# A change to a kernel

A Trainium2 kernel in Tile. Each change is traced through the code before it is run; then its result is given, and at the end why.

## The inputs

From the reference program:

~~~python
D_MODEL = 2048
BATCH = 1
SEQ = 256
DEPTH = 2
D_MIX = D_MODEL
EPS = 1e-6
SWA_HEAD_DIM = 64
SWA_HEADS = D_MIX // 2 // SWA_HEAD_DIM
SWA_KV_HEADS = 4
SWA_GROUP = SWA_HEADS // SWA_KV_HEADS
SWA_WIDTH = SWA_HEADS * SWA_HEAD_DIM
SWA_KV_WIDTH = SWA_KV_HEADS * SWA_HEAD_DIM
WINDOW = 128
ROT_DIM = SWA_HEAD_DIM // 4
ROPE_THETA = 500000.0
SG_WIDTH = D_MIX // 4
SG_GROUPS = 8
SG_GROUP_DIM = SG_WIDTH // SG_GROUPS
SG_CHUNK = 128
GLA_HEADS = 4
GLA_WIDTH = D_MIX // 4
GLA_DV = GLA_WIDTH // GLA_HEADS
GLA_DK = GLA_DV // 2
GLA_KEY_WIDTH = GLA_HEADS * GLA_DK
GLA_GATE_RANK = 16
GLA_GATE_TAU = 16.0
GLA_CHUNK = 64
IN_SIZES = (SWA_WIDTH, SWA_KV_WIDTH, SWA_KV_WIDTH,
            SG_WIDTH, SG_WIDTH,
            GLA_KEY_WIDTH, GLA_KEY_WIDTH, GLA_WIDTH,
            GLA_GATE_RANK,
            D_MIX)
IN_PROJ_WIDTH = SWA_WIDTH + 2 * SWA_KV_WIDTH + 2 * SG_WIDTH + 2 * GLA_KEY_WIDTH + GLA_WIDTH + GLA_GATE_RANK + D_MIX
CHUNK = 64
Q_BLOCK = 128
HA = 8
HB = 4
def setup_inputs(seed=0):
    out = dict(first_inputs(seed))
    for name, value in second_inputs(seed + 1).items():
        if name != "x":
            out[name + "_2"] = value
    return out
def setup_inputs(seed=0):
    import zlib
    import numpy as np
    out = dict(_drawn_inputs(seed))
    spreads = {}
    factors = {'swa_sinks': 7.861,
     'sg_ln_g': 6.328,
     'sg_ln_b': 8.0,
     'gla_b_gate': 3.141,
     'gla_norm_g': 2.973,
     'attn_norm_2': 3.655,
     'q_a_norm_2': 8.0,
     'kv_a_norm_2': 8.0,
     'lambda_q1_2': 7.929,
     'lambda_q2_2': 3.064,
     'lambda_k2_2': 3.648,
     'diff_subln_2': 5.616,
     'rel_bias_2': 7.268,
     'final_norm_2': 2.797}
    for name, (base, spread) in spreads.items():
        noise = np.random.default_rng([zlib.crc32(name.encode()), seed]).standard_normal(out[name].shape)
        drawn = base * np.exp(spread * noise) if base else spread * noise
        out[name] = __import__('jax').numpy.asarray(drawn.astype(out[name].dtype))
    for name, factor in factors.items():
        out[name] = (out[name] * factor).astype(out[name].dtype)
    return out
~~~

## The kernel

This version passes the check below. Parts that the changes do not touch are left out, as marked.

~~~python
import itertools
import math
from contextlib import ExitStack
import numpy as np
import concourse.bass as bass
import concourse.tile as tile
from concourse import mybir
from concourse._compat import with_exitstack
F32 = mybir.dt.float32
F32R = mybir.dt.float32r
I32 = mybir.dt.int32
U32 = mybir.dt.uint32
AF = mybir.ActivationFunctionType
ALU = mybir.AluOpType
AX = mybir.AxisListType
PSUM = bass.MemoryType.PSUM
ADD, SUB, MUL, MAX, MIN = ALU.add, ALU.subtract, ALU.mult, ALU.max, ALU.min
P = 128
S = 256
D = 2048
KT = D // P
DEPTH = 2
N1 = DEPTH
N2 = DEPTH
EPS = 1e-6
NEG = -1e30
DFF = 4 * D
C_ID, C_REV, C_ONE = 0, 128, 256
C_INV = 384
C_MISC = C_INV + 8
C_SWA = C_MISC + 8
C_CS = C_SWA + 256
C_LEV = C_CS + 128
C_CUM = C_LEV + 6 * 128
C_TAIL = C_CUM + 128
C_GM = C_TAIL + 128
C_MASK = C_GM + 7 * 128
C_MREV = C_MASK + 256
C_ALIBI = C_MREV + 256
C_END = C_ALIBI + 1024
# ... lines 41 to 87 left out
):
    nc = tc.nc
    V, A, PE, G = nc.vector, nc.scalar, nc.tensor, nc.gpsimd
    const = ctx.enter_context(tc.tile_pool(name="const", bufs=1))
    wp = ctx.enter_context(tc.tile_pool(name="wp", bufs=3))
    ring = ctx.enter_context(tc.tile_pool(name="ring", bufs=1))
    half = ctx.enter_context(tc.tile_pool(name="half", bufs=5))
    gacc = ctx.enter_context(tc.tile_pool(name="gacc", bufs=1))
    dr = ctx.enter_context(tc.tile_pool(name="dr", bufs=1, space=bass.MemoryType.DRAM))
    sm = ctx.enter_context(tc.tile_pool(name="sm", bufs=36))
    mm = ctx.enter_context(tc.tile_pool(name="mm", bufs=3, space=PSUM))
    aux = ctx.enter_context(tc.tile_pool(name="aux", bufs=4, space=PSUM))
    fin = ctx.enter_context(tc.tile_pool(name="fin", bufs=1, space=PSUM))
    uid = itertools.count()
    BUFS = {"act": 42, "pr": 6, "s": 4, "pT": 3, "y": 4, "k": 6}
    def tm(tag, shape=(P, 512), dt=F32):
        return ring.tile(list(shape), dt, tag=tag, bufs=BUFS[tag], name=f"{tag}{next(uid)}")
    def act_tile():
        return tm("act", (P, 2, S), F32R)
    def small(n=16):
        return sm.tile([P, 16], F32, tag="s", name=f"s{next(uid)}")[:, :n]
    def half_tile():
        return half.tile([P, S], F32, tag="h", name=f"h{next(uid)}")
    def gate_load(t, on):
        V.tensor_copy(out=t[0:1, 0:1], in_=on)
    def bank(pool=None, shape=(P, 512)):
        pool = pool or aux
        return pool.tile(list(shape), F32, tag="b", name=f"b{next(uid)}")
    C_RES = C_SWA
    cs = const.tile([P, C_RES], F32, name="cs")
# ... lines 118 to 122 left out
    junk = const.tile([P, 512], mybir.dt.bfloat16, name="junk")
    X = [[None] * 4 for _ in range(2)]
    def x_load(src, on=None):
        for n in range(4):
            for t in range(2):
                X[t][n] = tm("act")
                if on is not None:
                    gate_load(X[t][n], on)
                nc.sync.dma_start(out=X[t][n], in_=src[t * P:(t + 1) * P, n * 512:(n + 1) * 512])
    fm = const.tile([P, 3 * P], F32, name="fm")
    fmap = {}
    def fm_load(g, parts):
        st = tm("y")
        n = 0
        for names, ap in parts:
            r = ap.shape[0]
            (nc.sync if g == 0 else nc.gpsimd).dma_start(out=st[n:n + r, :P], in_=ap)
            for i, name in enumerate(names):
                fmap[name] = g * P + n + i * (r // len(names))
            n += r
        pb = bank()
        PE.transpose(pb[:, :n], st[:n, :P], ident[:n, :n])
        V.tensor_copy(out=fm[:, g * P:g * P + n], in_=pb[:, :n])
    def both(name, ap):
        return [(name, l) for l in range(DEPTH)], ap.rearrange("l (r p) -> (l r) p", p=P)
    fm_load(0, [(["c"], c.rearrange("l (r p) -> (l r) p", p=P))])
    def fill_fm():
        fm_load(1, [both("bmod", b_mod), both("gpre", g_pre)])
        fm_load(2, [both("gpost", g_post), both("an", attn_norm_2), both("mn", mlp_norm_2), both("qn", q_a_norm_2),
                    both("kvn", kv_a_norm_2)])
    def fv(name, k0=0, n=1):
        o = fmap[name] + k0
        return fm[:, o:o + n]
    sc = const.tile([P, KT], F32, name="sc")
    A.activation(out=sc, in_=fv("c", 0, KT), func=AF.Silu)
    sink_bc = const.tile([P, DEPTH, 16], F32, name="sink_bc")
    def gain_row(ap):
        o = const.tile([P, P], F32, tag="gain", name=f"gain{next(uid)}")
        nc.sync.dma_start(out=o, in_=ap.partition_broadcast(P))
        return o
    sgb = const.tile([P, DEPTH, 8], F32, name="sgb")
    def fill_vectors():
        nc.gpsimd.dma_start(out=sink_bc, in_=swa_sinks.partition_broadcast(P))
        for l in range(DEPTH):
            st = tm("y")
            nc.gpsimd.dma_start(out=st[:8, :P], in_=sg_b[l])
            pb = bank()
            PE.transpose(pb[:, :8], st[:8, :P], ident[:8, :8])
            V.tensor_copy(out=sgb[:, l, :], in_=pb[:, :8])
    lam_init = [0.8 - 0.6 * math.exp(-0.3 * l) for l in range(DEPTH)]
    neglam = const.tile([P, DEPTH], F32, name="neglam")
    def fill_lambda():
        lt = tm("y", (P, 4, DEPTH, 64))
        for i, v in enumerate((lambda_q1_2, lambda_k1_2, lambda_q2_2, lambda_k2_2)):
            nc.gpsimd.dma_start(out=lt[:, i], in_=v.partition_broadcast(P))
        lp = tm("y", (P, 2, DEPTH, 64))
        for i in range(2):
            V.tensor_tensor(out=lp[:, i], in0=lt[:, 2 * i], in1=lt[:, 2 * i + 1], op=MUL)
        ls = small(4)
        V.tensor_reduce(out=ls.rearrange("p (i l) -> p i l", i=2), in_=lp, axis=AX.X, op=ADD)
        le = small(4)
        A.activation(out=le, in_=ls, func=AF.Exp)
        V.tensor_tensor(out=neglam, in0=le[:, 2:4], in1=le[:, 0:2], op=SUB)
        for l in range(DEPTH):
            V.tensor_scalar(out=neglam[:, l:l + 1], in0=neglam[:, l:l + 1], scalar1=-lam_init[l],
                            scalar2=None, op0=ADD)
    def copy(eng, out, in_):
        if eng is A:
            A.copy(out=out, in_=in_)
        else:
            V.tensor_copy(out=out, in_=in_)
    def rstd(ss, n, width):
        a = small(width)
        V.tensor_scalar(out=a, in0=ss, scalar1=1.0 / n, scalar2=EPS, op0=MUL, op1=ADD)
        r = small(width)
        G.tensor_tensor(out=r, in0=a, in1=neghalf.to_broadcast([P, width]), op=ALU.pow)
        return r
    def put(dst, ps, scale=None):
        hi, lo = dst[:, 0, :], dst[:, 1, :]
        if scale is None:
            A.copy(out=hi, in_=ps)
            V.tensor_tensor(out=lo, in0=ps, in1=hi.bitcast(F32), op=SUB)
        else:
            A.activation(out=hi, in_=ps, func=AF.Copy, scale=scale)
            V.scalar_tensor_tensor(out=lo, in0=ps, scalar=scale, in1=hi.bitcast(F32), op0=MUL, op1=SUB)
    def put_sb(dst, full):
        hi, lo = dst[:, 0, :], dst[:, 1, :]
        A.copy(out=hi, in_=full)
        V.tensor_tensor(out=lo, in0=full, in1=hi.bitcast(F32), op=SUB)
    def raw_tile(tag="raw"):
        return wp.tile([P, 1024], F32, tag=tag, bufs={"raw": 5, "rawm": 2}[tag], name=f"{tag}{next(uid)}")
    def split(src, n):
        hi = wp.tile([P, 1024], F32R, tag="hi", name=f"hi{next(uid)}")
        lo = wp.tile([P, 1024], F32R, tag="lo", name=f"lo{next(uid)}")
        A.copy(out=hi[:, :n], in_=src)
        V.tensor_tensor(out=lo[:, :n], in0=src, in1=hi[:, :n].bitcast(F32), op=SUB)
        return hi, lo
    def w_unit(w, k0, n0, n):
        for k in range(k0, k0 + 4, 2):
            raw = raw_tile()
            nc.sync.dma_start(
                out=raw[:, :2 * n].rearrange("p (k n) -> p k n", k=2),
                in_=w[k * P:(k + 2) * P, n0:n0 + n].rearrange("(k p) n -> p k n", p=P))
            hi, lo = split(raw[:, :2 * n], 2 * n)
            yield (k, [(hi[:, j * n:(j + 1) * n], lo[:, j * n:(j + 1) * n]) for j in range(2)])
    def three(ps, xa, xb, wh, wl, first, last):
        PE.matmul(ps, lhsT=xa, rhs=wh, start=first, stop=False)
        PE.matmul(ps, lhsT=xa, rhs=wl, start=False, stop=False)
        PE.matmul(ps, lhsT=xb, rhs=wh, start=False, stop=last)
    bg = {"work": iter(()), "rate": 0.0, "due": 0.0}
    def background(gens, rate):
        bg.update(work=itertools.chain(*gens), rate=rate, due=0.0)
    def pump():
        bg["due"] += bg["rate"]
        while bg["due"] >= 1.0:
            bg["due"] -= 1.0
            next(bg["work"], None)
    def drain():
        for _ in bg["work"]:
            pass
    def gemm_chunk(w, xT, units, n0, n, after_unit=None):
        ps = [bank(mm) for _ in range(2)]
        for k0 in units:
            for kk, pairs in w_unit(w, k0, n0, n):
                for j, (wh, wl) in enumerate(pairs):
                    for t in range(2):
                        a = xT[kk + j]
                        three(ps[t][:, :n], a[:, 0, t * P:(t + 1) * P], a[:, 1, t * P:(t + 1) * P],
                              wh, wl, kk + j == units[0], kk + j == units[-1] + 3)
            if after_unit:
                after_unit()
        return [p[:, :n] for p in ps]
    def gemm(w, xT, units, chunks, evict, after_unit=None):
        for ci, (n0, n) in enumerate(chunks):
            ps = gemm_chunk(w, xT, units, n0, n, after_unit)
            for t in range(2):
                evict(ci, t, ps[t])
# ... lines 260 to 276 left out
    def turn(srcs, eng, m=None, tag="k"):
        pb = bank()
        for j, a in enumerate(srcs):
            if m is None:
                PE.transpose(pb[:, j * P:(j + 1) * P], a, ident)
            else:
                PE.matmul(pb[:, j * P:(j + 1) * P], lhsT=a, rhs=m, start=True, stop=True)
        o = tm(tag)
        copy(eng, o[:, :len(srcs) * P], pb[:, :len(srcs) * P])
        return o
    def y_turn(dst, ytm):
        for jj in range(0, 4, 2):
            pb = bank(shape=(P, 2, S))
            for j in range(2):
                for t in range(2):
                    PE.transpose(pb[:, j, t * P:(t + 1) * P], ytm[t][:, (jj + j) * P:(jj + j + 1) * P], ident)
            for j in range(2):
                put(dst[jj + j], pb[:, j, :])
    ssx = {}
    def x_done(t, n):
        if n == 0:
            ssx[t] = small(4)
        j = junk
        A.activation(out=j, in_=X[t][n], func=AF.Square, accum_out=ssx[t][:, n:n + 1])
    def x_rstd(t):
        a = small(1)
        V.tensor_reduce(out=a, in_=ssx[t], axis=AX.X, op=ADD)
        return rstd(a, D, 1)
    rope = const.tile([P, 2, 2, 16], F32, name="rope")
    def pieces(v):
        o, rest = [], v
        for _ in range(2):
            e = math.floor(math.log2(rest))
            q = math.floor(rest / 2.0 ** (e - 11)) * 2.0 ** (e - 11)
            o.append(q)
            rest -= q
        return o + [float(np.float32(rest))]
    magic = 1.5 * 2.0 ** 23
    def nearest(src, period):
        k = small(16)
        V.tensor_scalar(out=k, in0=src, scalar1=1.0 / period, scalar2=magic, op0=MUL, op1=ADD)
        V.tensor_scalar(out=k, in0=k, scalar1=-magic, scalar2=None, op0=ADD)
        return k
    def take(src, k, piece):
        V.scalar_tensor_tensor(out=src, in0=k, scalar=-piece, in1=src, op0=MUL, op1=ADD)
    def fill_rope():
        pi_ = tm("y", (2, P), I32)
        nc.gpsimd.dma_start(out=pi_, in_=positions.rearrange("o (t p) -> (o t) p", p=P))
        pf = tm("y", (2, P), F32)
        V.tensor_copy(out=pf, in_=pi_)
        pb = bank()
        PE.transpose(pb[:, :2], pf, ident[:2, :2])
        ps2 = small(2)
        V.tensor_copy(out=ps2, in_=pb[:, :2])
        ang = small(16)
        for t in range(2):
            V.tensor_scalar(out=ang[:, 8 * t:8 * t + 8], in0=cs[:, C_INV:C_INV + 8], scalar1=ps2[:, t:t + 1],
                            scalar2=None, op0=MUL)
        big, two = pieces(2048 * math.pi), pieces(2 * math.pi)
        k1 = nearest(ang, 2048 * math.pi)
        take(ang, k1, big[0])
        take(ang, k1, big[1])
        k2 = nearest(ang, 2 * math.pi)
        take(ang, k2, two[0])
        take(ang, k2, two[1])
        take(ang, k1, big[2])
        take(ang, k2, two[2])
        k3 = nearest(ang, 2 * math.pi)
        for q in two:
            take(ang, k3, q)
        lim = 3.1415925
        V.tensor_scalar(out=ang, in0=ang, scalar1=lim, scalar2=-lim, op0=MIN, op1=MAX)
        sn = small(16)
        A.activation(out=sn, in_=ang, func=AF.Sin)
        ab = small(16)
        V.scalar_tensor_tensor(out=ab, in0=ang, scalar=-1.0, in1=ang, op0=MUL, op1=MAX)
        V.tensor_scalar(out=ab, in0=ab, scalar1=-1.0, scalar2=math.pi / 2, op0=MUL, op1=ADD)
        cn = small(16)
        A.activation(out=cn, in_=ab, func=AF.Sin)
        for t in range(2):
            for j in range(2):
                V.tensor_copy(out=rope[:, t, 0, 8 * j:8 * j + 8], in_=cn[:, 8 * t:8 * t + 8])
            V.tensor_scalar(out=rope[:, t, 1, 0:8], in0=sn[:, 8 * t:8 * t + 8], scalar1=-1.0, scalar2=None, op0=MUL)
            V.tensor_copy(out=rope[:, t, 1, 8:16], in_=sn[:, 8 * t:8 * t + 8])
    def rotate(buf, nh, cos2, sin2, hf):
        m1 = half_tile() if nh * 2 * hf <= S else tm("s")
        m2 = half_tile() if nh * 2 * hf <= S else tm("y")
        a = m1[:, :nh * 2 * hf].rearrange("p (h d) -> p h d", h=nh)
        b = m2[:, :nh * 2 * hf].rearrange("p (h d) -> p h d", h=nh)
        V.tensor_tensor(out=a, in0=buf, in1=cos2.unsqueeze(1).to_broadcast([P, nh, 2 * hf]), op=MUL)
        V.tensor_tensor(out=b[:, :, :hf], in0=buf[:, :, hf:],
                        in1=sin2[:, :hf].unsqueeze(1).to_broadcast([P, nh, hf]), op=MUL)
        V.tensor_tensor(out=b[:, :, hf:], in0=buf[:, :, :hf],
                        in1=sin2[:, hf:].unsqueeze(1).to_broadcast([P, nh, hf]), op=MUL)
        V.tensor_tensor(out=buf, in0=a, in1=b, op=ADD)
    mod = {}
    def gemv(l, part, k0, nk, eng, tag):
        if (l, part) not in mod:
            mod[l, part] = const.tile([P, KT], F32, name=f"mod{l}_{part}")
# ... lines 376 to 379 left out
        acc = gacc.tile([P, 1024], F32, tag="gacc", name=f"gacc{next(uid)}")[:, :n]
        for u in range(0, KT, per):
# ... lines 382 to 391 left out
            if u + per == KT:
# ... lines 393 to 397 left out
                if part == 1:
                    V.scalar_tensor_tensor(out=o, in0=o, scalar=1.0, in1=fv(("gpre", l), k0, nk), op0=ADD, op1=MUL)
                elif part == 2:
                    V.tensor_tensor(out=o, in0=o, in1=fv(("gpost", l), k0, nk), op=MUL)
            yield
# ... lines 403 to 444 left out
    def gla(l, qk, vg, cg, zs, yT):
# ... lines 446 to 451 left out
        gate_up = half.tile([17, S], F32, tag="h", name=f"gate_up{l}")
# ... lines 453 to 479 left out
        def decay(lv):
            eb = bank()
            for t in range(2):
                for hp in range(2):
                    PE.matmul(eb[:, blocks[2 * t + hp]], lhsT=la[:, t, hp * P:(hp + 1) * P],
                              rhs=gc[lv // 4][:, (lv % 4) * P:(lv % 4 + 1) * P], start=True, stop=True)
            e = tm("s", (P, 516))[:, :512]
            A.activation(out=e, in_=eb, func=AF.Exp)
            return e
# ... lines 489 to 522 left out
        for c_ in range(3):
            t, ci = divmod(c_, 2)
            r = slice(ci * 64, (ci + 1) * 64)
            new = half.tile([P, 2, P], F32, tag="st", bufs=3, name=f"st{next(uid)}")
# ... lines 527 to 618 left out
    def block1(l, phases, split_k, order, prepare, need_gate):
# ... lines 620 to 625 left out
        rb = const.tile([P, S], F32, tag="rb", name=f"rb{l}")
        V.tensor_copy(out=rb, in_=pb[:, :S])
        hT, yT, val = {}, {}, {}
        def ytiles(k0, n):
            for k in range(k0, k0 + n):
                yT[k] = act_tile()
        def home(name, t):
            if (name, t) not in val:
                val[name, t] = small(16) if name == "cg" else tm("pr" if name == "kv" else "act")
            return val[name, t]
        def places(name, t, ps):
            if name == "v0":
                return [("v", home("v", t)[:, :264], ps)]
            if name == "v1":
                return [("v", home("v", t)[:, 264:], ps[:, :248]), ("cg", home("cg", t), ps[:, 248:])]
            return [(name, home(name, t), ps)]
        def finish(name, t, src):
# ... lines 643 to 649 left out
            for nm, o, a in places(name, t, src):
                if src is val.get((name, t)):
                    a = o
                if name[0] == "z":
                    A.activation(out=o, in_=a, func=AF.Silu)
                elif name[0] == "s":
                    A.activation(out=o, in_=a, func=AF.Gelu_apprx_tanh)
                elif a is not o:
                    A.copy(out=o, in_=a)
                if name == "kv":
# ... lines 660 to 675 left out
        def get(name):
            return [val[name, t] for t in range(2)]
        def mix(name):
            zs = [[val[f"z{j}", t] for j in range(4)] for t in range(2)]
            if name == "SWA":
                ytiles(0, 8)
                swa(l, [get("q0"), get("q1")], get("kv"), zs, yT)
            elif name == "GLA":
                ytiles(12, 4)
                gla(l, get("qk"), get("v"), get("cg"), zs, yT)
# ... lines 686 to 695 left out
        for p, units in enumerate(phases):
# ... lines 697 to 700 left out
            for name in order:
                if name in CH1:
                    if split_k is None or name in split_k:
                        project(name, units, p == 0, end)
                    elif end:
                        project(name, sum(phases, ()), True, True)
                elif end:
                    mix(name)
        x_load(x[0] if l == 0 else spill, val["sv", 1][0:1, 0:1])
# ... lines 710 to 721 left out
        def ev_o(ci, t, ps):
            A.activation(out=junk, in_=ps, func=AF.Square, accum_out=sso[t][:, ci:ci + 1])
            o = tm("act")
            outs[t][ci] = o
            V.tensor_tensor(out=o, in0=ps, in1=ggb[ci], op=MUL)
# ... lines 727 to 739 left out
    def x_turn(n, gname, dst):
        for jj in range(0, 4, 2):
            pb = bank(shape=(P, 2, S))
            for j in range(2):
                kt = 4 * n + jj + j
                for t in range(2):
                    PE.transpose(pb[:, j, t * P:(t + 1) * P], X[t][n][:, (jj + j) * P:(jj + j + 1) * P], ident)
            for j in range(2):
                kt = 4 * n + jj + j
                dst[kt] = act_tile()
                put(dst[kt], pb[:, j, :], scale=fv(gname, kt))
# ... lines 751 to 776 left out
    def block2(l, xT, r):
# ... lines 778 to 780 left out
        def ev_p0(ci, t, ps):
            o = tm("pr")
            p0[t][ci] = o
            A.activation(out=o[:, :288], in_=ps, func=AF.Copy, scale=r[t])
# ... lines 785 to 840 left out
                for i in range(2):
                    qn[4 * hf + 2 * h2 + i] = o[:, i, :]
            for t in range(2):
                pb = bank()
                for k in range(3):
                    hi, lo = (w[:, :768].rearrange("p (h c) -> p h c", h=4)[:, :, P:192] for w in parts[k])
                    three(pb[:, :256], cT[k][:, 0, t * P:(t + 1) * P], cT[k][:, 1, t * P:(t + 1) * P],
                          hi, lo, k == 0, k == 2)
                copy(A, qr[t][:, hf * 256:(hf + 1) * 256], pb[:, :256])
        kn, vv = {}, [[None, None], [None, None]]
        for hf in range(2):
            raw = raw_tile()
            nc.sync.dma_start(out=raw, in_=w_ukv_2[l, :, hf * 1024:(hf + 1) * 1024])
            hi, lo = split(raw, 1024)
            for h2 in range(2):
                pb = bank(shape=(P, 2, S))
                for i in range(2):
                    o = (2 * h2 + i) * 256
                    PE.matmul(pb[:, i, :], lhsT=hi[:, o:o + P], rhs=cT[3][:, 0, :], start=True, stop=False)
                    PE.matmul(pb[:, i, :], lhsT=hi[:, o:o + P], rhs=cT[3][:, 1, :], start=False, stop=False)
                    PE.matmul(pb[:, i, :], lhsT=lo[:, o:o + P], rhs=cT[3][:, 0, :], start=False, stop=True)
                o = tm("act", (P, 2, S))
                copy(A, o, pb)
                for i in range(2):
                    kn[4 * hf + 2 * h2 + i] = o[:, i, :]
            for t in range(2):
                pb = bank()
                vh, vl = (w.rearrange("p (h c) -> p h c", h=4)[:, :, P:256] for w in (hi, lo))
                three(pb, cT[3][:, 0, t * P:(t + 1) * P], cT[3][:, 1, t * P:(t + 1) * P], vh, vl, True, True)
                vv[t][hf] = tm("act")
                copy(A, vv[t][hf], pb)
        qrT = []
        for t in range(2):
            rotate(qr[t].rearrange("p (h d) -> p h d", h=8), 8, rope2[t][:, :64], rope2[t][:, 64:], 32)
            qrT.append(turn([qr[t][:, j * P:(j + 1) * P] for j in range(4)], A))
        def score_a(t, h, o, nk):
            PE.matmul(o, lhsT=qn[h][:, t * P:(t + 1) * P], rhs=kn[h][:, :nk], start=True, stop=False)
            PE.matmul(o, lhsT=qrT[t][:, (h // 2) * P:(h // 2 + 1) * P], rhs=krz[:, h % 2, :nk],
                      start=False, stop=True)
        def bias_a(t, h, nh):
            nk = P * (t + 1)
            return [(slice(0, nh), msk[:, S - nk:S].unsqueeze(1).to_broadcast([P, nh, nk]))]
        attend(8, score_a, bias_a, 192 ** -0.5, lambda b, h: vv[b][h // 4][:, (h % 4) * P:(h % 4 + 1) * P], mix)
        pr = [[None] * 3 for _ in range(2)]
        def ev_p(ci, t, ps):
            pr[t][ci] = tm("pr")
            A.activation(out=pr[t][ci], in_=ps, func=AF.Copy, scale=r[t])
        gemm(w_in_2[l], xT, units, [(576 + 512 * j, 512) for j in range(3)], ev_p)
        qT = [turn([pr[t][0][:, h * P:(h + 1) * P] for h in range(4)], A) for t in range(2)]
        kT = [turn([pr[t][1][:, h * P:(h + 1) * P] for h in range(4)], A) for t in range(2)]
        vb = [pr[t][2] for t in range(2)]
        ali = [tm("act", (P, 2, S)) for _ in range(2)]
        for i in range(2):
            gate_load(ali[i][:, 0, :], vb[1][0:1, 0:1])
            nc.sync.dma_start(out=ali[i], in_=cst[:, C_ALIBI + 512 * i:C_ALIBI + 512 * (i + 1)].rearrange(
                "p (a b) -> p a b", a=2))
        sub = gain_row(diff_subln_2[l])
        V.tensor_scalar(out=sub, in0=sub, scalar1=1.0 - lam_init[l], scalar2=None, op0=MUL)
        ys = []
        for t in range(2):
            nk = P * (t + 1)
            per = 4 // (t + 1)
            ob = bank()
            for h0 in range(0, 4, per):
                sbs = [bank(), bank()]
                for i in range(per):
                    for b in range(t + 1):
                        for n in range(2):
                            o = (i * (t + 1) + b) * P
                            PE.matmul(sbs[n][:, o:o + P],
                                      lhsT=qT[t][n * 64:(n + 1) * 64, (h0 + i) * P:(h0 + i + 1) * P],
                                      rhs=kT[b][n * 64:(n + 1) * 64, (h0 + i) * P:(h0 + i + 1) * P],
                                      start=True, stop=True)
                ev = []
                for n in range(2):
                    bias = [(slice(i, i + 2), ali[(h0 + i) // 2][:, :, S - nk:]) for i in range(0, per, 2)]
                    ev.append(softmax(sbs[n][:, :per * nk].rearrange("p (h k) -> p h k", h=per), per, nk, bias, 0.125))
                (e0, r0), (e1, r1) = ev
                V.tensor_scalar(out=r1, in0=r1, scalar1=neglam[:, l:l + 1], scalar2=None, op0=MUL)
                for i in range(per):
                    V.tensor_scalar(out=e1[:, i, :], in0=e1[:, i, :], scalar1=r1[:, i:i + 1], scalar2=None, op0=MUL)
                    V.scalar_tensor_tensor(out=e0[:, i, :], in0=e0[:, i, :], scalar=r0[:, i:i + 1],
                                           in1=e1[:, i, :], op0=MUL, op1=ADD)
                pT = turn([e0[:, i, b * P:(b + 1) * P] for i in range(per) for b in range(t + 1)], A, tag="pT")
                for i in range(per):
                    for b in range(t + 1):
                        o = (i * (t + 1) + b) * P
                        PE.matmul(ob[:, (h0 + i) * P:(h0 + i + 1) * P], lhsT=pT[:, o:o + P],
                                  rhs=vb[b][:, (h0 + i) * P:(h0 + i + 1) * P], start=(b == 0), stop=(b == t))
            ys.append(head_norm([ob[:, h * P:(h + 1) * P] for h in range(4)], sub))
        for j in range(4):
            mix[8 + j] = act_tile()
        y_turn([mix[8 + j] for j in range(4)], ys)
        pr = [[None] * 3 for _ in range(2)]
        gemm(w_in_2[l], xT, units, [(2112 + 512 * j, 512) for j in range(3)], ev_p)
        qT = [turn([pr[t][0][:, h * P:(h + 1) * P] for h in range(4)], A, rev) for t in range(2)]
        kT = [turn([pr[t][1][:, h * P:(h + 1) * P] for h in range(4)], A) for t in range(2)]
        vc = [pr[t][2] for t in range(2)]
        rb = [tm("act") for _ in range(3)]
        srcs = [(0, 0, 4, 0), (1, 0, 2, 1), (1, 2, 2, 2)]
        for t, h0, nh, i in srcs:
            nk = P * (t + 1)
            gate_load(rb[i], vc[1][0:1, 0:1])
            v = rb[i].rearrange("p (h k) -> p h k", h=nh)
            nc.sync.dma_start(out=v, in_=bass.AP(rel_rev_2.tensor, (l * 4 + h0) * 384 + 129 - P * t,
                                                 [[1, P], [384, nh], [1, nk]]))
            V.tensor_tensor(out=v, in0=v, in1=msk[:, 512 - nk:512].unsqueeze(1).to_broadcast([P, nh, nk]), op=ADD)
        def score_c(t, h, o, nk):
            for b in range(t + 1):
                PE.matmul(o[:, b * P:(b + 1) * P], lhsT=qT[t][:, h * P:(h + 1) * P], rhs=kT[b][:, h * P:(h + 1) * P],
                          start=True, stop=True)
        def bias_c(t, h, nh):
            i = 0 if t == 0 else 1 + h // 2
            return [(slice(0, nh), rb[i].rearrange("p (h k) -> p h k", h=nh))]
        mc = {}
        attend(4, score_c, bias_c, 128 ** -0.5, lambda b, h: vc[b][:, h * P:(h + 1) * P], mc, m=rev)
        for h in range(4):
            mix[12 + h] = mc[h]
        mT = {}
        def ev_o(ci, t, ps):
            xc = X[t][ci]
            V.tensor_tensor(out=xc, in0=ps, in1=xc, op=ADD)
            x_done(t, ci)
            if t == 1:
                x_turn(ci, ("mn", l), mT)
        gemm(w_o_2[l], mix, units, [(512 * j, 512) for j in range(4)], ev_o)
        r2 = []
        for t in range(2):
            a = x_rstd(t)
            b = small(1)
            V.tensor_tensor(out=b, in0=a, in1=a, op=MUL)
            r2.append(b)
        hT = {}
        nT = {}
        def up(qd):
            for g in range(2):
                ps = [bank(aux if g % 2 else mm if f < 3 else fin) for f in range(4)]
                for u in range(4):
                    for kk, pairs in w_unit(w_up_2[l], 4 * u, qd * 1024 + g * 512, 512):
                        for f in range(4):
                            for j, (wh, wl) in enumerate(pairs):
                                a = mT[kk + j]
                                PE.matmul(ps[f], lhsT=wh[:, f * P:(f + 1) * P], rhs=a.rearrange("p a b -> p (a b)"),
                                          start=(kk + j == 0), stop=False)
                                PE.matmul(ps[f][:, S:], lhsT=wl[:, f * P:(f + 1) * P], rhs=a[:, 0, :],
                                          start=False, stop=(kk + j == KT - 1))
                for f in range(4):
                    b = half_tile()
                    A.copy(out=b, in_=ps[f][:, S:])
                    s = half_tile()
                    V.tensor_tensor(out=s, in0=ps[f][:, :S], in1=b, op=ADD)
                    s2 = half_tile()
                    V.scalar_tensor_tensor(out=s2, in0=s, scalar=0.0, in1=s, op0=MAX, op1=MUL)
                    k = qd * 8 + g * 4 + f
                    hT[k] = act_tile()
                    put_sb(hT[k], s2)
        def down(qd):
            def ev(ci, t, ps):
                xc = X[t][ci]
                V.scalar_tensor_tensor(out=xc, in0=ps, scalar=r2[t], in1=xc, op0=MUL, op1=ADD)
                if qd == 7:
                    x_done(t, ci)
                    if t == 1 and l + 1 < N2:
                        x_turn(ci, ("an", l + 1), nT)
            gemm(w_down_2[l], hT, tuple(range(qd * 8, qd * 8 + 8, 4)), [(512 * j, 512) for j in range(4)], ev)
        up(0)
        for qd in range(1, 8):
            up(qd)
            down(qd - 1)
        down(7)
        return nT
    def small2(t):
        o = rope2_t[t]
        return o
    rope2_c = const.tile([P, 2, 128], F32, name="rope2")
    rope2_t = [rope2_c[:, t, :] for t in range(2)]
    def fill_rope2():
        rp = tm("y")
        nc.gpsimd.dma_start(out=rp[:, :128], in_=cst[:, C_CS:C_CS + 128])
        for t in range(2):
            co, si = rp[:, 64 * t:64 * t + 32], rp[:, 64 * t + 32:64 * t + 64]
            V.tensor_copy(out=rope2_t[t][:, 0:32], in_=co)
            V.tensor_copy(out=rope2_t[t][:, 32:64], in_=co)
            V.tensor_scalar(out=rope2_t[t][:, 64:96], in0=si, scalar1=-1.0, scalar2=None, op0=MUL)
            V.tensor_copy(out=rope2_t[t][:, 96:128], in_=si)
    spill = dr.tile([S, D], F32, name="spill")
    def mods(l, part, *ranges, eng=V, tag="rawm"):
        return [gemv(l, part, k0, nk, eng, tag) for k0, nk in ranges]
    def run(gens):
        for g in gens:
            for _ in g:
                pass
    ORDER = ["q0", "q1", "kv", "z0", "z1", "SWA", "qk", "v0", "v1", "z2", "z3", "GLA", "su", "sv", "SG"]
    def prepare0(p):
        drain()
        if p == 0:
            background(mods(0, 1, (4, 4)) + mods(0, 0, (4, 4)), 16 / 12)
        elif p == 1:
            fill_rope()
            fill_vectors()
            background(mods(0, 1, (8, 8)) + mods(0, 0, (8, 8)), 32 / 12)
        else:
            background(mods(0, 2, (0, 8), (8, 8)) + mods(1, 1, (0, 8)) + mods(1, 0, (0, 8)), 64 / 40)
    def prepare1(p):
        drain()
        if p == 0:
            background(mods(1, 1, (8, 8)) + mods(1, 0, (8, 8)), 32 / 8)
        else:
            background(mods(1, 2, (0, 8), (8, 8)), 32 / 44)
    fill_fm()
    run(mods(0, 1, (0, 4), tag="raw"))
    x_load(x[0])
    for n in range(4):
        for t in range(2):
            x_done(t, n)
    run(mods(0, 0, (0, 4), tag="raw"))
    mask1 = const.tile([P, 512], F32, tag="mask", name="mask1")[:, :S]
    nc.gpsimd.dma_start(out=mask1, in_=cst[:, C_SWA:C_SWA + S])
    if N1:
        block1(0, [(0,), (4,), (8, 12)], None, ORDER, prepare0, lambda: None)
    if N1 > 1:
        block1(1, [(0, 4), (8, 12)], ("z0", "z1", "z2", "z3"), ["z0", "z1", "z2", "z3"] + [n for n in ORDER if n[0] != "z"],
               prepare1, drain)
    if N2:
        fill_lambda()
        fill_rope2()
        msk = const.tile([P, 512], F32, tag="mask", name="msk")
        nc.sync.dma_start(out=msk, in_=cst[:, C_MASK:C_MASK + 512])
        xT = {}
        for n in range(4):
            x_turn(n, ("an", 0), xT)
        for l in range(N2):
            r = [x_rstd(t) for t in range(2)]
            xT = block2(l, xT, r)
        r = [x_rstd(t) for t in range(2)]
        for n in range(4):
            fb = tm("y")
            nc.sync.dma_start(out=fb, in_=final_norm_2[n * 512:(n + 1) * 512].partition_broadcast(P))
            for t in range(2):
                o = tm("s")
                V.scalar_tensor_tensor(out=o, in0=X[t][n], scalar=r[t], in1=fb, op0=MUL, op1=MUL)
                nc.sync.dma_start(out=out[0, t * P:(t + 1) * P, n * 512:(n + 1) * 512], in_=o)
    else:
        for t in range(2):
            for n in range(4):
                nc.sync.dma_start(out=out[0, t * P:(t + 1) * P, n * 512:(n + 1) * 512], in_=X[t][n])
_INS = ['x', 'c', 'positions', 'w_mod', 'b_mod', 'g_pre', 'g_post', 'w_in', 'w_out', 'swa_sinks', 'sg_w', 'sg_b',
        'sg_ln_g', 'sg_ln_b', 'gla_w_gate_up', 'gla_b_gate', 'gla_norm_g', 'attn_norm_2', 'w_in_2', 'q_a_norm_2',
        'kv_a_norm_2', 'w_uq_2', 'w_ukv_2', 'lambda_q1_2', 'lambda_k1_2', 'lambda_q2_2', 'lambda_k2_2',
        'diff_subln_2', 'rel_bias_2', 'w_o_2', 'mlp_norm_2', 'w_up_2', 'w_down_2', 'final_norm_2']
_OUTS = [((1, S, D), 'float32')]
def _layout(name, a):
    if name == 'rel_bias_2':
        a = np.concatenate([a[..., ::-1], np.repeat(a[..., :1], 64, axis=-1)], axis=-1)
    return np.ascontiguousarray(a)
def kernel(**inputs):
    import concourse.bacc as _bacc
    from concourse.bass_utils import run_bass_kernel_spmd as _run
    nc = _bacc.Bacc("TRN2", target_bir_lowering=False, num_devices=1)
    arrays, args = {}, []
    named = [(n, _layout(n, np.asarray(inputs[n]))) for n in _INS] + [('cst', _constants())]
    for name, a in named:
        arrays[f"in_{name}_dram"] = a
        args.append(nc.dram_tensor(f"in_{name}_dram", a.shape, mybir.dt.from_np(a.dtype), kind="ExternalInput").ap())
    for i, (shape, dtype) in enumerate(_OUTS):
        dt = mybir.dt.from_np(np.dtype(dtype))
        args.append(nc.dram_tensor(f"out_{i}_dram", shape, dt, kind="ExternalOutput").ap())
    with tile.TileContext(nc) as tc:
        kernel_body(tc, *args)
    r = _run(nc, [arrays], core_ids=[0])
    return r.results[0]["out_0_dram"]
~~~

## The check

Each version is built for the chip and then run in the instruction-level simulator with its race detector on. The run must end, and the outputs must be finite and agree with the reference within bounds. A version can fail by a data race, a semaphore race, a deadlock, NaN or inf, wrong values, a read of memory that it has not written, or a refusal by the build. The simulator fills memory that was never written with NaN and refuses most reads of bytes that still belong to an earlier tile. Tile gives a tile its slot at its first write; tiles of one tag take their slots in the order in which the code first writes them, while other ready work may be reordered; a deadlock over slots is found when the kernel is built. The race detector takes semaphore waits and drains, with what follows from them, as order. Queue order serves between TensorE's matmuls and transposes, except in the row-tile case below; on another engine it does not order a compute instruction's write after an earlier compute instruction's read, whatever the distance. It also counts as data races, when nothing orders them, two engines on one PSUM bank and 32-partition quadrant, reads included; two matmuls from different row tiles of one tiling mode into one bank and quadrant; and two Pool instructions in which different Q7 cores both read or both write the same 16 partitions, the cores being counted from each operand's start partition. A wait on an engine's compute instruction covers its earlier compute instructions. Most reads of SBUF or PSUM bytes last written under another tensor's name are refused, padding included.

## Change 1, to the kernel above

~~~diff
--- before.py
+++ after.py
@@ -1038,13 +1038,15 @@
         elif p == 1:
             fill_rope()
             fill_vectors()
-            background(mods(0, 1, (8, 8)) + mods(0, 0, (8, 8)), 32 / 12)
+            background(mods(0, 1, (8, 4)) + mods(0, 0, (8, 4)), 16 / 12)
+        elif p == 2:
+            background(mods(0, 1, (12, 4)) + mods(0, 0, (12, 4)), 16 / 12)
         else:
-            background(mods(0, 2, (0, 8), (8, 8)) + mods(1, 1, (0, 8)) + mods(1, 0, (0, 8)), 64 / 40)
+            background(mods(0, 2, (0, 8), (8, 8)) + mods(1, 1, (0, 8)) + mods(1, 0, (0, 8)), 64 / 23)
     def prepare1(p):
         drain()
         if p == 0:
-            background(mods(1, 1, (8, 8)) + mods(1, 0, (8, 8)), 32 / 8)
+            background(mods(1, 1, (8, 8)) + mods(1, 0, (8, 8)), 32 / 24)
         else:
             background(mods(1, 2, (0, 8), (8, 8)), 32 / 44)
     fill_fm()
@@ -1057,9 +1059,9 @@
     mask1 = const.tile([P, 512], F32, tag="mask", name="mask1")[:, :S]
     nc.gpsimd.dma_start(out=mask1, in_=cst[:, C_SWA:C_SWA + S])
     if N1:
-        block1(0, [(0,), (4,), (8, 12)], None, ORDER, prepare0, lambda: None)
+        block1(0, [(0,), (4,), (8,), (12,)], None, ORDER, prepare0, lambda: None)
     if N1 > 1:
-        block1(1, [(0, 4), (8, 12)], ("z0", "z1", "z2", "z3"), ["z0", "z1", "z2", "z3"] + [n for n in ORDER if n[0] != "z"],
+        block1(1, [(0, 4), (8, 12)], None, ["z0", "z1", "z2", "z3"] + [n for n in ORDER if n[0] != "z"],
                prepare1, drain)
     if N2:
         fill_lambda()
~~~

### Trace

1. Hunks in order.
 - `prepare0`, p == 1: the `(8, 8)` ranges of parts 1 and 0 become `(8, 4)`, rate 16/12. A new p == 2 takes `(12, 4)` at 16/12. The `else` keeps its four gate and next-layer generators, rate 64/40 to 64/23. Touches `mod[0, *]`, `mod[1, 1]`, `mod[1, 0]`, `gacc`, `rawm`.
 - `prepare1`, p == 0: rate 32/8 to 32/24.
 - `block1(0, ...)`: phases `(0,), (4,), (8, 12)` become four single-unit phases. Touches `act` (hT, homes).
 - `block1(1, ...)`: `split_k` goes from the four z names to `None`, so every chunk is accumulated over two phases. Touches `act`, `pr` and `s` homes.

2. Do the modulation columns still cover 0..15 for layer 0? The start runs `(0, 4)`, p = 0 queues `(4, 4)`, p = 1 `(8, 4)`, p = 2 `(12, 4)`. Each `prepare0(p)` begins with `drain()`, which completes the range queued one phase earlier. Phase 1 uses unit 4, phase 2 unit 8, phase 3 unit 12, so each range is drained at the `prepare0` call of its own phase. The `else` is now reached only at p = 3, the last phase. The call site of `prepare` is in the omitted part of `block1`; the pairing of `(4, 4)` with phase 1 matches it. Widths of 4 already occur in `(0, 4)` and `(4, 4)`, and `fv(("gpre", l), k0, nk)` takes any k0. Coverage closes.

3. `need_gate` for layer 0 is `lambda: None`, so the gate (part 2) must be traced by pumping alone. Is the new rate enough? The widths give 12 projection chunks: q0, q1, kv, qk, v0, v1, su, sv and four z. At one pump per unit the last phase now has 12 pumps, not 24.
 Old: 24 × 1.6 = 38.4 steps. New: 12 × 64/23 = 33.39, so `while bg["due"] >= 1.0` has taken 33 steps. A range of 8 tiles takes 16 yields, in agreement with 32/12 for two of them, so part 2 needs 32. The final write stands under `if u + per == KT` before `yield`, so the 32nd `next` makes it. 33 covers 32 by one step. The pump call lies in the omitted `project`; the old constants 16/12 and 32/12 agree with 12 per phase.
 The leftover 31 steps belong to layer 1's parts 1 and 0; `prepare1(0)` starts with `drain()`. Closed.

4. `prepare1` rate: phase 0 of layer 1 now projects 12 chunks × 2 units = 24 pumps, and 24 × 32/24 = 32. Any float shortfall is taken by `drain()` at p = 1. The gate of layer 1 has `need_gate` = `drain`. Closed.

5. Do the 42 `act` slots suffice? Homes in `act`: q0, q1, qk, v, su, sv and four z, two tiles each, 20 in all; kv takes two of six `pr`, cg two of 36 small tiles.
 Layer 0, phase 0: X 8 + hT 4 + homes 20 = 32. Middle phases use four hT, with a turnover of at most four more. Last: hT 4 + homes 20 + yT as mixed, below the earlier case with 8 hT.
 Layer 1, phase 0: X 8 + hT 8 + 20 = 36. Turnover to phase 1: if all X and both hT sets were live, 44 exceeds 42. Can that become a cycle?

6. The second hT set is first written after all phase 0 homes. The old hT tiles are released by phase 0 matmuls, which need weights, PSUM banks and homes already claimed, nothing from phase 1. So the write waits and then proceeds; the excess only delays. X columns 0 and 1 also have no remaining reader once their hT is made, on the printed lines. In phase 1: hT 8 + homes 20, the same load as the earlier last phase of layer 0 with `(8, 12)` and `None`. With `ytiles(0, 8)` it is 36 at most. Mixer internals are omitted, but the same set of live homes was present there. No cycle found.

7. Are layer 1's partial homes written before being added to? `project(name, units, p == 0, end)` passes first = True in phase 0 for every name and `home` is keyed by `(name, t)`. `places` splits v at 264: 264 + 248 = 512, with 16 for cg, so all bytes are covered. In `gemm_chunk`, start is `kk + j == units[0]` and stop `units[-1] + 3`: (0, 4) gives 0 and 7; (8, 12) gives 8 and 15; (12,) gives 12 and 15. Each phase is its own accumulation group with `first_mm`, which the Trainium skill requires of a group's first matmul.

8. Order: layer 1's list puts z first, then q0, q1, kv, SWA, so `mix` finds its `val` entries finished. `rope` is filled at p = 1, before SWA in p = 3. The additions of partials are float32, so values shift only by rounding.

9. Forecast: no fault is established. The riskiest access is the layer 0 gate read without a drain; 33 steps against 32 closes it. Residual doubt lies in the omitted `project`, `finish` and slot pressure at layer 1's phase turnover. A pass is expected.

Verdict before the run: it passes the check (chance of passing: 85 in 100).

### Result

The version passed the check.

## Why change 1 passed

A near version read memory that it had not written, or went out of bounds:

~~~text
RuntimeError: Attempt to read data for sbuf tensor mod0_2_2167 (id: 402) accessed memory that's uninitialized
~~~

From that version to this one:

~~~diff
--- before.py
+++ after.py
@@ -1043,5 +1043,5 @@
             background(mods(0, 1, (12, 4)) + mods(0, 0, (12, 4)), 16 / 12)
         else:
-            background(mods(0, 2, (0, 8), (8, 8)) + mods(1, 1, (0, 8)) + mods(1, 0, (0, 8)), 64 / 28)
+            background(mods(0, 2, (0, 8), (8, 8)) + mods(1, 1, (0, 8)) + mods(1, 0, (0, 8)), 64 / 23)
     def prepare1(p):
         drain()
~~~

Layer 0's gate, part 2, is most exposed: its `need_gate` is `lambda: None`, so nothing drains the generators before the gate is read. `mods(0, 2, (0, 8), (8, 8))` must finish through `pump()` calls in the last phase. That phase is now one unit long. With 12 projection chunks, `bg["due"]` grows by 12 × 64/23 = 33.39, so 33 steps run. Two ranges of 16 yields need 32, and the column write under `if u + per == KT` precedes its `yield`. The line that keeps it right is `64 / 23`.

The near version differs only there. With `64 / 28` it gets 12 × 64/28 = 27.43, so 27 steps: the first range completes at 16, and the second stops at 11 of 16, before its write. Columns 8 to 15 of `mod0_2` then have no writer when the gate is read. The message names `mod0_2_2167` as uninitialized, which fits. `prepare1(0)` does call `drain()`, but likely after that read.

The deciding rule, that a read of never-written bytes such as the gate's is refused, comes from the check and the message. The pump call and `per` are in left-out lines; the rates 16/12 and 32/12 imply the counts. Simulator runs only; not run on a chip.

The trace in hindsight. The forecast was right. Step 3 decided it: it counted 33 steps against 32 at the undrained gate and step 9 named that read the riskiest access. The near version's failure on `mod0_2` confirms that spot and that 27 steps are too few. The pass settles the doubt in steps 5 and 6 about a slot cycle at 44 `act` tiles against 42, for the build. Steps 2, 3, 5 and 6 rested on the left-out parts of `block1`, `project`, `gemv` and the mixers; the 16 yields per range were inferred from the rates.

To carry over. When a change shortens the phase that paces background generators, multiply the pumps left by the new rate and compare the floor with the steps needed before the first read that no `drain()` precedes.
